# A change to a kernel

A Trainium2 kernel in Tile. Each change is traced through the code before it is run; then its result is given, and at the end why.

## The inputs

From the reference program:

~~~python
D_MODEL = 1024
BATCH = 1
SEQ = 256
DEPTH = 2
MIX_WIDTH = D_MODEL
M_HEADS = 4
M_HEAD_DIM = (MIX_WIDTH // 2) // M_HEADS
M_WIDTH = M_HEADS * M_HEAD_DIM
A_HEADS = 8
A_HEAD_DIM = (MIX_WIDTH - M_WIDTH) // A_HEADS
A_WIDTH = A_HEADS * A_HEAD_DIM
D_FF = 4 * D_MODEL
CONV_WIDTH = 5
M_CHUNK = 64
DILATED_PATTERNS = ((128, 1), (512, 4), (2048, 16))
BAND_BLOCK = 64
ROPE_THETA = 10000.0
NORM_EPS = 1e-6
NEG_INF = -1e30
IN_SPLITS = (M_WIDTH, M_WIDTH, M_WIDTH, M_WIDTH, 2 * M_HEADS, 2 * M_HEADS, A_WIDTH, A_WIDTH, A_WIDTH)
IN_WIDTH = 4 * M_WIDTH + 4 * M_HEADS + 3 * A_WIDTH
MIX_WIDTH_2 = D_MODEL
GM_HEADS = 4
GM_WIDTH = MIX_WIDTH_2 // 2
GM_HEAD_DIM = GM_WIDTH // GM_HEADS
GM_CHUNK = 128
GLA_HEADS = 4
GLA_WIDTH = MIX_WIDTH_2 - GM_WIDTH
GLA_DV = GLA_WIDTH // GLA_HEADS
GLA_KEY_WIDTH = GLA_WIDTH // 2
GLA_DK = GLA_KEY_WIDTH // GLA_HEADS
GLA_GATE_RANK = 16
GLA_TAU = 16.0
GLA_CHUNK = 64
D_FF_2 = 2816
N_EXPERTS = 8
TOP_K = 2
D_FF_EXPERT = 3584
def setup_inputs(seed=0):
    out = dict(first_inputs(seed))
    for name, value in second_inputs(seed + 1).items():
        if name != "x":
            out[name + "_2"] = value
    return out
def setup_inputs(seed=0):
    import zlib
    import numpy as np
    out = dict(_drawn_inputs(seed))
    spreads = {}
    factors = {'gate_i_b': 8.0,
     'head_norm_g': 3.349,
     'gm_ln_g_2': 2.943,
     'gm_ln_b_2': 8.0,
     'gla_ba_2': 3.503}
    for name, (base, spread) in spreads.items():
        noise = np.random.default_rng([zlib.crc32(name.encode()), seed]).standard_normal(out[name].shape)
        drawn = base * np.exp(spread * noise) if base else spread * noise
        out[name] = __import__('jax').numpy.asarray(drawn.astype(out[name].dtype))
    for name, factor in factors.items():
        out[name] = (out[name] * factor).astype(out[name].dtype)
    return out
~~~

## The kernel

This version passes the check below. Parts that the changes do not touch are left out, as marked.

~~~python
from contextlib import ExitStack, contextmanager, nullcontext
import numpy as np
import concourse.bacc as bacc
import concourse.bass as bass
import concourse.tile as tile
from concourse import mybir
from concourse.bass_utils import run_bass_kernel_spmd
F32 = mybir.dt.float32
F32R = mybir.dt.float32r
BF16 = mybir.dt.bfloat16
I32 = mybir.dt.int32
AF = mybir.ActivationFunctionType
OP = mybir.AluOpType
AX = mybir.AxisListType
P = 128
D = 1024
SEQ = 256
BIG = float(2.0 ** 99)
class Env:
    pass
def shape_constants():
    c = {}
# ... lines 23 to 43 left out
    same = (i[:, None] // 64) == (i[None, :] // 64)
# ... lines 45 to 62 left out
RANKS = (-1, 0, 6, 1, 5, 2, 4, 3)
WIN = (1024, 0, 512, 2064, 2576, 3088, 1536)
DENSE = (512, 256, 512, 512, 512, 512)
DENSE_AT = tuple(sum(DENSE[:f]) for f in range(len(DENSE)))
def units(w, rows, cols):
    out = []
    for r, m in rows:
        for c, n in cols:
            b = w[..., r:r + m, c:c + n]
            b = b.reshape(*w.shape[:-2], m // P, P, n)
            out.append(np.moveaxis(b, -3, -2).reshape(*w.shape[:-2], P, m // P * n))
    return np.ascontiguousarray(np.stack(out, axis=-3))
def every(n, step=512):
    return [(i, step) for i in range(0, n, step)]
# ... lines 77 to 124 left out
def setup(nc, tc, I, stack):
    E = Env()
    E.nc, E.tc, E.I = nc, tc, I
    pool = lambda name, bufs=1, **k: stack.enter_context(tc.tile_pool(name=name, bufs=bufs, **k))
    E.cp = pool("cp")
    E.wp = pool("wp")
    E.xp = pool("xp")
    E.ps = pool("ps", 4, space=bass.MemoryType.PSUM)
    E.X = [E.xp.tile([P, D], F32, name=f"X{b}", tag=f"X{b}") for b in range(2)]
    E.xx = E.xp.tile([P, 8, 2, 2, P], F32R, name="xx")
    E.xh, E.xl = (E.xx[:, :, i].rearrange("p k b t -> p b k t") for i in range(2))
    E.yh = E.xp.tile([P, 8, SEQ], F32R, name="yh")
    E.yl = E.xp.tile([P, 8, SEQ], F32R, name="yl")
    E.ident = E.cp.tile([P, P], F32, name="ident")
    nc.scalar.dma_start(E.ident, I["c_ident"])
    E.nhalf = E.cp.tile([P, 8], F32, name="nhalf")
    nc.gpsimd.memset(E.nhalf, -0.5)
    early = E.cp.tile([P, 8], F32, name="early")
    nc.scalar.activation(early, E.nhalf, AF.Square)
    E.uid = E.nraw = 0
    E.st = {}
    E.extra, E.pieces, E.fetched, E.ready = None, 4, [], []
    return E
def mm_tile(E, tag="mm", shape=(P, 512)):
    E.uid += 1
    return E.ps.tile(list(shape), F32, tag=tag, name=f"{tag}{E.uid}")
def raw_tile(E):
    E.uid += 1
    E.nraw += 1
    pool, tag, bufs = (E.extra, "rawx", 3) if E.extra is not None and E.nraw % 7 >= 4 else (E.wp, "raw", 4)
    return pool.tile([P, 4, 512], F32, tag=tag, bufs=bufs, name=f"raw{E.uid}")
def fetch_unit(E, src, k, n):
    raw = raw_tile(E).rearrange("p a b -> p (a b)")[:, 0:k * n]
    E.nc.sync.dma_start(raw, src)
    return raw
def parts_of(E, r, k, n):
    E.uid += 1
    hi = E.wp.tile([P, 4 * 512], F32R, tag="hi", bufs=4, name=f"hi{E.uid}")
    lo = E.wp.tile([P, 4 * 512], F32R, tag="lo", bufs=4, name=f"lo{E.uid}")
    step = max(1, k // E.pieces) * n
    for c in range(0, k * n, step):
        E.last = split_parts(E, r[:, c:c + step], hi[:, c:c + step], lo[:, c:c + step])
    return tuple(x[:, 0:k * n].rearrange("p (k n) -> p k n", k=k) for x in (hi, lo))
def load_unit(E, src, k, n):
    if E.ready:
        return E.ready.pop(0)
    return parts_of(E, E.fetched.pop(0) if E.fetched else fetch_unit(E, src, k, n), k, n)
def in_order(E, yes=True):
    return E.tc.manual_schedule(engines={E.nc.vector.engine, E.nc.scalar.engine}) if yes else nullcontext()
@contextmanager
def behind(E, ins):
    with ExitStack() as s:
        for i in ins:
            s.enter_context(E.tc.issue_after(i.ins))
        yield
def mm3(E, out, ah, al, wh, wl, start, stop):
    nc = E.nc
    nc.tensor.matmul(out, lhsT=ah, rhs=wh, start=start, stop=False)
    nc.tensor.matmul(out, lhsT=ah, rhs=wl, start=False, stop=False)
    nc.tensor.matmul(out, lhsT=al, rhs=wh, start=False, stop=stop)
def project(E, cols, ah, al, tag="acc", nblk=2):
    for _ in project_steps(E, cols, ah, al, tag, nblk):
        pass
def project_steps(E, cols, ah, al, tag="acc", nblk=2, fine=False):
    units = [[load_unit(E, w[u], 4, n) for u in range(2)] for w, n, _ in cols]
    for b in range(nblk):
        outs = []
        for (_, n, evac), un in zip(cols, units):
# ... lines 193 to 201 left out
        if b == 0 and nblk == 2 and not fine:
            yield
            for (_, _, evac), out in zip(cols, outs):
                evac(0, out)
def project_T(E, w, n, evac, tag="acc"):
    nc = E.nc
    units = [load_unit(E, w[u], 4, n) for u in range(2)]
    for j in range(n // P):
        out = mm_tile(E, tag)
        f = slice(P * j, P * j + P)
        for k in range(8):
            wh, wl = (a[:, k % 4, f] for a in units[k // 4])
            nc.tensor.matmul(out, lhsT=wh, rhs=E.xx[:, k].rearrange("p a b t -> p (a b t)"), start=k == 0, stop=False)
            nc.tensor.matmul(out[:, 0:256], lhsT=wl, rhs=E.xh[:, :, k, :], start=False, stop=k == 7)
        evac(j, out[:, 0:256], out[:, 256:512])
def both(E, out, a, b):
    return E.nc.vector.tensor_tensor(out, a, b, op=OP.add)
def split_T(E, src, nchunk, hi, lo, scale=None):
    nc = E.nc
    pt = mm_tile(E)
# ... lines 222 to 226 left out
        nc.vector.tensor_tensor(lo, v, hi.bitcast(F32), op=OP.subtract)
# ... lines 228 to 234 left out
def rsqrt(E, pool, v, n, name):
    E.uid += 1
    r = pool.tile([P, n], F32, tag=name, bufs=2, name=f"{name}{E.uid}")
    E.root = E.nc.gpsimd.tensor_tensor(r, v, E.nhalf[:, 0:n], op=OP.pow)
    return r
def rms_scale(E, pool, x, name):
    nc = E.nc
    E.uid += 1
    sq = pool.tile([P, D], BF16, tag="sq", bufs=1, name=f"sq{E.uid}")
    ss = pool.tile([P, 1], F32, tag="ss", bufs=4, name=f"ss{E.uid}")
    nc.scalar.activation(sq, x, AF.Square, scale=1.0 / 32.0, accum_out=ss)
    v = pool.tile([P, 1], F32, tag="sv", bufs=4, name=f"sv{E.uid}")
    nc.vector.tensor_scalar(v, ss, 1e-6, None, OP.add)
    return rsqrt(E, pool, v, 1, name)
def first_setup(E, pool):
    nc, I = E.nc, E.I
    F = Env()
    F.p = pool
    t = lambda name, shape, dt=F32: pool.tile(list(shape), dt, name=name, tag=name)
# ... lines 254 to 274 left out
def first_constants(E, F):
    nc, I, pool = E.nc, E.I, F.p
    gsel = pool.tile([P, 8], F32, tag="gsel0", name="gsel0")
    mm = pool.tile([P, 512], F32, tag="tmp", bufs=5, name="mm0")
    for dst, src in ((F.rope, "rope"), (F.nbias, "nbias"), (gsel, "gsel"), (mm, "mmask")):
        nc.sync.dma_start(dst, I["c_" + src])
    with behind(E, [E.root]):
        for dst, src in ((F.gsel, gsel), (F.mmask, mm), (F.identr, E.ident)):
            nc.gpsimd.tensor_copy(dst, src)
def rev(a, n):
    return bass.AP(tensor=a.tensor, offset=a.offset + n - 1, ap=[a.ap[0], [-1, n]])
def first_norm(E, F, l, b, r=None):
# ... lines 287 to 291 left out
    for h in range(2):
        E.uid += 1
        u = p.tile([P, 512], F32, tag="tmp", bufs=5, name=f"nx{E.uid}")
# ... lines 295 to 298 left out
def first_layer(E, F, l, then, begin):
    nc, I, p = E.nc, E.I, F.p
    X = E.X
    def t(tag, shape, dt=F32, bufs=1):
        E.uid += 1
        return p.tile(list(shape), dt, tag=tag, bufs=bufs, name=f"{tag}_{E.uid}")
# ... lines 305 to 311 left out
    def ev_v(b, ps):
        nc.scalar.activation(F.va[b][:, :, 0:P], ps.rearrange("p (h d) -> p h d", h=4), AF.Copy)
    yield from project_steps(E, [(w_in(1024), 512, ev_v)], E.xh, E.xl)
    def conv_part(i):
        def evac(j, a, b):
            m = mT[i][:, j, 2:258]
            nc.scalar.activation(m, a, AF.Copy)
            both(E, m, m, b)
        return evac
# ... lines 321 to 339 left out
    def ev_gates(j, a, b):
        nc.scalar.activation(gs, a, AF.Identity, bias=gb)
        both(E, gs, gs, b)
# ... lines 343 to 374 left out
    def ev_rope(i):
        def evac(b, ps):
# ... lines 377 to 380 left out
            uv, wv = u.rearrange("p (h d) -> p h d", d=64), w.rearrange("p (h d) -> p h d", d=64)
            bc = lambda o, n: F.rope[:, b, o:o + n].unsqueeze(1).to_broadcast([P, 8, n])
            nc.vector.tensor_tensor(uv, sv, bc(0, 64), op=OP.mult)
            nc.gpsimd.tensor_tensor(wv[:, :, 0:32], sv[:, :, 32:64], bc(64, 32), op=OP.mult)
# ... lines 385 to 391 left out
    def turn(i, b, u):
        pt = mm_tile(E)
        for c in range(4):
            nc.tensor.transpose(pt[:, c * P:(c + 1) * P], u[:, c * P:(c + 1) * P], E.ident)
        nc.scalar.activation(qkT[i][:, :, P * b:P * b + P], pt.rearrange("p (c t) -> p c t", t=P), AF.Copy)
    conv(0)
    project(E, [(w_in(2064), 512, ev_rope(0))], E.xh, E.xl)
    conv(1)
    av = [t(f"av{b}", [P, 512]) for b in range(2)]
    def ev_av(b, ps):
        nc.scalar.activation(av[b], ps, AF.Copy)
    project(E, [(w_in(2576), 512, ev_rope(1))], E.xh, E.xl)
    project(E, [(w_in(3088), 512, ev_av)], E.xh, E.xl)
# ... lines 405 to 408 left out
    def mlstm_weights(h):
        S = mm_tile(E, "acc")
# ... lines 411 to 414 left out
        for d in range(2):
            W = mm_tile(E)
# ... lines 417 to 421 left out
            e = t("w1", [P, 384], bufs=10)
            cut = 256 if d == 0 else P
            r = 32 * d + h
            nc.scalar.activation(e[:, 0:cut], W[:, 0:cut], AF.Exp, bias=cT[:, 0, r:r + 1])
# ... lines 426 to 429 left out
    def mlstm_out(h, pw):
        for b in range(2):
            N = mm_tile(E, "acc")
            nv = N[:, 0:258].rearrange("p (d f) -> p d f", d=2)
            for d in range(2):
                if d == 0:
                    parts = [(0, pw[0][:, P:256])] if b == 0 else [(0, pw[0][:, 0:P]), (1, pw[0][:, 256:384])]
                else:
                    parts = [(0, pw[1][:, 0:P]), (1, pw[1][:, 256:384])] if b == 0 else [(1, pw[1][:, P:256])]
                for j, (k, a) in enumerate(parts):
                    nc.tensor.matmul(nv[:, d, :], lhsT=a, rhs=F.va[k][:, h, :], start=j == 0, stop=j == len(parts) - 1)
            dn = t("dn", [P, 2], bufs=2)
# ... lines 442 to 448 left out
            junk = t("junk", [P, P], BF16, bufs=2)
            nc.scalar.activation(junk, hh, AF.Square, scale=2.0 / np.sqrt(128.0), accum_out=hs[b][:, h:h + 1])
    att = {}
    def attend(b, h):
        if h == 0:
            att[b] = (mm_tile(E, "acc"), t("al", [P, 8], bufs=2))
        r = 64 * (h % 2)
        ps = mm_tile(E)
        nc.tensor.matmul(ps[:, 0:256], lhsT=qkT[0][r:r + 64, h // 2, P * b:P * b + P], rhs=qkT[1][r:r + 64, h // 2, :],
                         start=True, stop=True)
        e, nm = t("w1", [P, 384], bufs=10)[:, 0:256], t("anm", [P, 1], bufs=4)
        nc.vector.tensor_tensor_reduce(e, ps[:, 0:256], F.nbias[:, b, :], 1.0, BIG, OP.add, OP.min, nm)
        nc.scalar.activation(e, e, AF.Exp, bias=nm, scale=-1.0, accum_out=att[b][1][:, h:h + 1])
        return b, h, ps, e
    def attend_out(b, h, ps, e):
        o = att[b][0]
        for k in range(2):
            nc.tensor.transpose(ps[:, 256 + P * k:256 + P * k + P], e[:, P * k:P * k + P], E.ident)
        eT = t("w1", [P, 384], bufs=10)[:, 0:256]
        nc.scalar.activation(eT, ps[:, 256:512], AF.Copy)
        for k in range(2):
            nc.tensor.matmul(o[:, 64 * h:64 * h + 64], lhsT=eT[:, P * k:P * k + P], rhs=av[k][:, 64 * h:64 * h + 64],
                             start=k == 0, stop=k == 1)
        if h == 7:
            attend_end(b)
    def attend_end(b):
        o, lt = att[b]
        rl = t("arl", [P, 8], bufs=2)
        nc.vector.reciprocal(rl, lt)
        oa = t("tmp", [P, 512], bufs=5)
        nc.vector.tensor_tensor(oa.rearrange("p (h d) -> p h d", d=64), o.rearrange("p (h d) -> p h d", d=64),
                                rl.unsqueeze(2).to_broadcast([P, 8, 64]), op=OP.mult)
        split_T(E, oa, 4, E.yh[:, 4:8, P * b:P * b + P], E.yl[:, 4:8, P * b:P * b + P])
    hg = t("tmp", [P, 512], bufs=5)
    nc.gpsimd.dma_start(hg, I["head_norm_g"][l].partition_broadcast(P))
    ogate = {}
    def ev_o(b, ps):
        mg = t("tmp", [P, 512], bufs=5)
        nc.scalar.activation(mg, ps, AF.Tanh, scale=0.5)
        nc.vector.scalar_tensor_tensor(mg, mg, 1.0, hg, op0=OP.add, op1=OP.mult)
        ogate[b] = mg
# ... lines 490 to 503 left out
    for b in range(2):
        nc.vector.tensor_scalar(hs[b], hs[b], 4e-6, None, OP.add)
        r = rsqrt(E, p, hs[b], 4, "hr")
        for h in range(4):
            s = slice(P * h, P * h + P)
            nc.vector.scalar_tensor_tensor(hm[b][:, s], hm[b][:, s], r[:, h:h + 1], ogate[b][:, s], op0=OP.mult, op1=OP.mult)
        split_T(E, hm[b], 4, E.yh[:, 0:4, P * b:P * b + P], E.yl[:, 0:4, P * b:P * b + P])
    rs2 = []
    def ev_out(b, f, ps):
        s = X[b][:, 512 * f:512 * f + 512]
        nc.vector.tensor_tensor(s, ps, s, op=OP.add)
        if b == 1 and f == 1:
            next(steps)
        split_T(E, s, 4, E.xh[:, b, 4 * f:4 * f + 4, :], E.xl[:, b, 4 * f:4 * f + 4, :], scale=g2[:, 4 * f:4 * f + 4])
        if f == 1:
            r = rms_scale(E, p, X[b], "rs")
            q = t("rq", [P, 1], bufs=2)
            nc.vector.tensor_tensor(q, r, r, op=OP.mult)
            rs2.append(q)
    def up(f, hh, hl):
        def square(ps):
            u = t("tmp", [P, 512], bufs=5)
            nc.scalar.activation(u, ps, AF.Relu)
            nc.vector.tensor_tensor(u, u, u, op=OP.mult)
            return u
        def evac(b, ps):
            split_T(E, square(ps), 4, hh[:, :, P * b:P * b + P], hl[:, :, P * b:P * b + P])
        def evac_T(j, a, b):
            u = t("tmp", [P, 512], bufs=5)[:, 0:256]
            nc.scalar.activation(u, a, AF.Copy)
            both(E, u, u, b)
            nc.vector.scalar_tensor_tensor(u, u, 0.0, u, op0=OP.max, op1=OP.mult)
            split_parts(E, u, hh[:, j, :], hl[:, j, :])
        if f == 0:
            yield from project_steps(E, [(I["w_up"][l, 0:2], 512, evac)], E.xh, E.xl, tag="mm")
        else:
            project_T(E, I["w_up"][l, 2 * f:2 * f + 2], 512, evac_T, tag="mm")
    def ev_down(b, o, ps):
        s = X[b][:, 512 * o:512 * o + 512]
        nc.vector.scalar_tensor_tensor(s, ps, rs2[b], s, op0=OP.mult, op1=OP.add)
        if o == 1:
            if b == 1:
                next(begin())
            then(b)
    steps = ffn(E, up, [512] * 8, lambda f, o: I["w_down"][l, 2 * f + o], ev_down)
    out_project(E, I["w_out"][l], (1, 0), ev_out)
    run(steps)
def run(steps):
    for _ in steps:
        pass
def out_project(E, w, order, evac, loaded=None):
    acc = [[mm_tile(E, "acc") for _ in range(2)] for _ in range(2)]
    units = [[load_unit(E, w[2 * u + f], 4, 512) for f in range(2)] for u in order]
    if loaded is not None:
        loaded()
    for b in range(2):
        s = slice(P * b, P * b + P)
        for i, u in enumerate(order):
            for f in range(2):
                wh, wl = units[i][f]
                for c in range(4):
                    k = 4 * u + c
                    mm3(E, acc[b][f], E.yh[:, k, s], E.yl[:, k, s], wh[:, c, :], wl[:, c, :],
                        i == 0 and c == 0, i == 1 and c == 3)
        for f in range(2):
            evac(b, f, acc[b][f])
def ffn(E, up, widths, w_down, evac, nblk=2):
    ng = len(widths)
    parts = [(E.yh[:, 4 * i:4 * i + 4, 0:P * nblk], E.yl[:, 4 * i:4 * i + 4, 0:P * nblk]) for i in range(2)]
    yield from up(0, *parts[0])
    acc = None
    for f in range(ng):
        if f + 1 < ng:
            run(up(f + 1, *parts[(f + 1) % 2]))
        if acc is None:
            acc = [[mm_tile(E, "acc") for _ in range(2)] for _ in range(nblk)]
        if f == ng - 2:
            continue
        last = f == ng - 1
        todo = [f - 1, f] if last else [f]
        units = {}
        for g in todo:
# ... lines 586 to 588 left out
        if not last:
            order.sort(key=lambda v: v[2])
        for b, g, o in order:
            (wh, wl), (hh, hl) = units[g][o], parts[g % 2]
            nch, s = widths[g] // P, slice(P * b, P * b + P)
            for c in range(nch):
                mm3(E, acc[b][o], hh[:, c, s], hl[:, c, s], wh[:, c, :], wl[:, c, :],
                    g == 0 and c == 0, g == ng - 1 and c == nch - 1)
            if g == ng - 1:
                evac(b, o, acc[b][o])
def first_end(E, F, b):
    nc, p = E.nc, F.p
    if b == 0:
        F.fg = p.tile([P, D], F32, name="fg", tag="qT")
        nc.gpsimd.dma_start(F.fg, E.I["final_g"][0].partition_broadcast(P))
    r = rms_scale(E, p, E.X[b], "rs")
    nc.vector.scalar_tensor_tensor(E.X[b], E.X[b], r, F.fg, op0=OP.mult, op1=OP.mult)
    split_X(E, b)
ALPHA = float(4.0 ** 0.25)
NEXP = 8
FE = 3584
def second_setup(E, pool):
    nc, I = E.nc, E.I
    G = Env()
    G.p = pool
    def tmp():
        E.uid += 1
        return pool.tile([P, 512], F32, tag="tmp", bufs=4, name=f"tmp{E.uid}")
    G.tmp = tmp
    G.tri = pool.tile([P, 6, P], F32, name="tri")
    G.csel = pool.tile([P, 2], F32, name="csel")
# ... lines 620 to 622 left out
def router_setup(E, G):
    nc, I, pool = E.nc, E.I, G.p
    t = lambda name, shape: pool.tile(list(shape), F32, name=name)
    G.slot, G.before, col = t("slot", [P, P]), t("before", [P, 8, 8]), t("scol", [P, 2, 8])
    G.lg, G.sel = ([t(f"{n}{b}", [P, 8]) for b in range(2)] for n in ("lg", "sel"))
    G.rw, G.rsum, part = t("rw", [P, 2, 8, 8]), t("rsum", [P, 16]), t("rpart", [P, 2, 8])
    G.lp, G.xT = {}, {}
    nc.gpsimd.dma_start(G.slot, I["c_slot"])
# ... lines 631 to 633 left out
    for a in (1, 0):
        nc.gpsimd.tensor_tensor(G.rw[:, a], G.rw[:, 0], col[:, a, :].unsqueeze(2).to_broadcast([P, 8, 8]), op=OP.mult)
    nc.vector.tensor_reduce(part, G.rw.rearrange("p a c e -> p a e c"), axis=AX.X, op=OP.add)
    ps = mm_tile(E)
    nc.tensor.matmul(ps[:, 0:16], lhsT=G.tri[:, 5, :], rhs=part.rearrange("p a e -> p (a e)"), start=True, stop=True)
    nc.vector.tensor_scalar(G.rsum[:, 0:8], ps[:, 0:8], -1.0, None, OP.mult)
    nc.vector.tensor_copy(G.rsum[:, 8:16], ps[:, 8:16])
def halves(x):
    return [x[:, 512 * h:512 * h + 512] for h in range(2)]
def half_stats(E, p, h, b):
    if h == 0:
        E.uid += 1
        E.st[b] = p.tile([P, 2, 6], F32, tag="bst", bufs=2, name=f"bst{E.uid}")
    E.nc.vector.bn_stats(E.st[b][:, h, :], halves(E.X[b])[h])
def deep_norm(E, p, b, f, g, bias, summed=None, stats=None):
    for h, s in enumerate(halves(E.X[b])):
        E.nc.vector.scalar_tensor_tensor(s, s, ALPHA, f[h], op0=OP.mult, op1=OP.add)
        if summed is not None:
            summed(b, h)
        half_stats(E, p, h, b)
    mean, r = norm_halves(E, p, b, g, bias)
    if stats is not None:
        stats(b, mean, r)
def norm_halves(E, p, b, g, bias, done=None):
    nc = E.nc
    E.uid += 1
    mv = p.tile([P, 2], F32, tag="bmv", bufs=2, name=f"bmv{E.uid}")
    v = p.tile([P, 1], F32, tag="bv", bufs=2, name=f"bv{E.uid}")
# ... lines 662 to 664 left out
    g, bias, half = halves(g), halves(bias), halves(E.X[b])
    for h, s in enumerate(half):
        nc.vector.scalar_tensor_tensor(s, s, mv[:, 0:1], g[h], op0=OP.subtract, op1=OP.mult)
    for h, s in enumerate(half):
        nc.vector.scalar_tensor_tensor(s, s, r, bias[h], op0=OP.mult, op1=OP.add)
        if done is not None:
            done(b, h)
    return mv[:, 0:1], r
def split_X(E, b):
    for h in range(2):
        split_T(E, E.X[b][:, 512 * h:512 * h + 512], 4, E.xh[:, b, 4 * h:4 * h + 4, :], E.xl[:, b, 4 * h:4 * h + 4, :])
def mixer(E, l, place, then, begin=None, out_loaded=None, **norm):
    nc, I = E.nc, E.I
    X = E.X
    def t(tag, shape, dt=F32, bufs=1):
        E.uid += 1
        return p.tile(list(shape), dt, tag=tag, bufs=bufs, name=f"{tag}_{E.uid}")
    w_in = lambda c: I["w_in_2"][l, c // 256:c // 256 + 2]
    first = project_steps(E, [(w_in(512), 512, lambda b, ps: ev_gv(b, ps)), (w_in(1536), 512, lambda b, ps: ev_v(b, ps))],
                          E.xh, E.xl)
    next(first)
    yield
    G, p = place()
# ... lines 688 to 697 left out
    for c in range(1, 4):
        nc.gpsimd.memset(qz[c], 0.0)
    sg = t("sg", [P, 4, SEQ])
    gm = {}
    def ev_gv(b, ps):
        w = G.tmp()
        nc.scalar.activation(w, ps, AF.Gelu)
        bst, mv, v = t("gst", [P, 4, 6], bufs=2), t("gmv", [P, 4, 2], bufs=2), t("gvv", [P, 4], bufs=2)
# ... lines 706 to 710 left out
        for h in range(4):
            s = slice(P * h, P * h + P)
            nc.vector.tensor_scalar(w[:, s], w[:, s], mv[:, h, 0:1], r[:, h:h + 1], OP.subtract, OP.mult)
        nc.vector.tensor_tensor(w, w, lg, op=OP.mult)
        nc.vector.tensor_tensor(w, w, lb, op=OP.add)
        gm[b] = w
    gv = [t(f"gv{b}", [P, 512]) for b in range(2)]
    def ev_v(b, ps):
        nc.scalar.activation(gv[b], ps, AF.Copy)
    run(first)
    aT = t("aT", [17, SEQ])
    nc.vector.memset(aT, 1.0)
    def ev_alr(j, a, b):
        nc.scalar.activation(aT[0:16, :], a[0:16], AF.Copy)
        both(E, aT[0:16, :], aT[0:16, :], b[0:16])
    project_T(E, I["w_alr"][l], P, ev_alr)
    gg = [t(f"gg{b}", [P, 512]) for b in range(2)]
    def ev_g(b, ps):
        w = G.tmp()
        nc.scalar.activation(w, ps, AF.Tanh, scale=0.5)
        nc.vector.scalar_tensor_tensor(gg[b], w, 1.0, ps, op0=OP.add, op1=OP.mult)
        nc.gpsimd.tensor_tensor(gg[b], gg[b], ng, op=OP.mult)
# ... lines 733 to 735 left out
    for b in range(2):
        nc.tensor.matmul(z[:, 256 * b:256 * b + 256], lhsT=aT[:, P * b:P * b + P], rhs=wa2, start=True, stop=True)
    la = G.tmp()
    nc.scalar.activation(la, z, AF.Abs)
    nc.scalar.activation(la, la, AF.Exp, scale=-1.0)
    nc.scalar.activation(la, la, AF.Ln, bias=1.0)
    nc.vector.scalar_tensor_tensor(la, z, 0.0, la, op0=OP.min, op1=OP.subtract)
    run(steps)
    for b in range(2):
# ... lines 745 to 758 left out
    ep, en, es, dc = t("ep", [P, 2, 256]), t("en", [P, 2, 256]), t("es", [P, 2, 256]), t("dc", [P, 2, 4])
    flat = lambda a: a.rearrange("p b f -> p (b f)")
    nc.scalar.activation(flat(ep), cum, AF.Exp)
    nc.scalar.activation(flat(en), cum, AF.Exp, scale=-1.0)
    nc.scalar.activation(flat(es), rest, AF.Exp)
    nc.scalar.activation(dc, dcp[:, 0:8].rearrange("p (q c) -> p q c", q=2), AF.Exp)
# ... lines 765 to 768 left out
    def ev_qk(b, ps):
# ... lines 770 to 774 left out
        for c in range(2):
            nc.tensor.transpose(pt[:, c * P:c * P + P], q[:, c * P:c * P + P], E.ident)
            nc.tensor.transpose(pt[:, 256 + c * P:256 + c * P + P], k[:, c * P:c * P + P], E.ident)
        nc.scalar.activation(qT[b], pt[:, 0:256].rearrange("p (c t) -> p c t", c=2), AF.Copy)
        nc.scalar.activation(kT[b], pt[:, 256:512].rearrange("p (c t) -> p c t", c=2), AF.Copy)
        for j in range(2):
            if 2 * b + j:
# ... lines 782 to 791 left out
    for c in range(3):
# ... lines 793 to 797 left out
        for q in range(2):
            for j in range(2):
                s = slice(64 * j, 64 * j + 64)
                own = kv[s, 256 * q + P * j:256 * q + P * j + P]
                if c == 0:
                    nc.vector.tensor_copy(st[1][s, q, :], own)
                else:
                    nc.vector.scalar_tensor_tensor(st[c + 1][s, q, :], st[c][s, q, :], dc[s, q, c:c + 1], own,
                                                   op0=OP.mult, op1=OP.add)
    def ev_gu(j, a, b):
        u = G.tmp()[:, 0:256]
        nc.scalar.activation(u, a, AF.Copy)
        both(E, u, u, b)
        nc.scalar.activation(u, u, AF.Gelu)
        nc.vector.tensor_tensor(u, u, sg[:, j, :], op=OP.mult)
        split_parts(E, u, E.yh[:, j, :], E.yl[:, j, :])
    project_T(E, w_in(0), 512, ev_gu)
    for b in range(2):
        ow = [mm_tile(E) for _ in range(2)]
        o = []
        for h in range(4):
# ... lines 819 to 826 left out
            o.append(ov)
        ss, ob = t("oss", [P, 4], bufs=2), G.tmp()
        for h in range(4):
            junk = t("junk", [P, P], BF16)
            nc.scalar.activation(junk, o[h], AF.Square, scale=2.0 / np.sqrt(128.0), accum_out=ss[:, h:h + 1])
        nc.vector.tensor_scalar(ss, ss, 4e-6, None, OP.add)
        r = rsqrt(E, p, ss, 4, "or")
        for h in range(4):
            s = slice(P * h, P * h + P)
            nc.vector.scalar_tensor_tensor(ob[:, s], o[h], r[:, h:h + 1], gg[b][:, s], op0=OP.mult, op1=OP.mult)
        split_T(E, ob, 4, E.yh[:, 4:8, P * b:P * b + P], E.yl[:, 4:8, P * b:P * b + P])
    parts = [{}, {}]
    def ev_out(b, f, ps):
        parts[b][f] = ps
        if f == 1:
            if b == 1 and begin is not None:
                next(begin())
            with in_order(E, b == 1 and begin is None):
                deep_norm(E, G.p, b, [parts[b][0], parts[b][1]], mg, mb, **norm)
                then(b)
    out_project(E, I["w_out_2"][l], (0, 1), ev_out, out_loaded)
def split_parts(E, v, hi, lo):
    a = E.nc.scalar.activation(hi, v, AF.Copy)
    return a, E.nc.vector.tensor_tensor(lo, v, hi.bitcast(F32), op=OP.subtract)
def norm_rows(E, p, l, c, tag="row8", bufs=1):
    E.uid += 1
    row = p.tile([P, 2048], F32, tag=tag, bufs=bufs, name=f"rows{E.uid}")
    E.nc.gpsimd.dma_start(row, E.I["srow"][l, c:c + 2048].partition_broadcast(P))
    return row[:, 0:1024], row[:, 1024:2048]
def swiglu_up(E, p, wg, wu, n, ah, al, nblk, hh, hl):
    nc = E.nc
    sg = {}
    def ev_gate(b, ps):
        E.uid += 1
        sg[b] = p.tile([P, 512], F32, tag="tmp", bufs=4, name=f"sg{E.uid}")
        nc.scalar.activation(sg[b][:, 0:n], ps, AF.Silu)
    def ev_up(b, ps):
        u = sg[b]
        nc.vector.tensor_tensor(u[:, 0:n], u[:, 0:n], ps, op=OP.mult)
        s = slice(P * b, P * b + P)
        split_T(E, u, n // P, hh[:, 0:n // P, s], hl[:, 0:n // P, s])
    yield from project_steps(E, [(wg, n, ev_gate), (wu, n, ev_up)], ah, al, tag="mm", nblk=nblk)
def swiglu_up_T(E, p, wg, wu, n, hh, hl):
    nc = E.nc
    sg = {}
    def tmp():
        E.uid += 1
        return p.tile([P, 512], F32, tag="tmp", bufs=4, name=f"wide{E.uid}")
    def ev_gate(j, a, b):
        if j % 2 == 0:
            sg[j // 2] = tmp().rearrange("p (c t) -> p c t", c=2)
        u = sg[j // 2][:, j % 2, :]
        nc.scalar.activation(u, a, AF.Copy)
        both(E, u, u, b)
        nc.scalar.activation(u, u, AF.Silu)
    def ev_up(j, a, b):
        if j % 2 == 0:
            sg["u"] = tmp().rearrange("p (c t) -> p c t", c=2)
        u, g = sg["u"][:, j % 2, :], sg[j // 2][:, j % 2, :]
        nc.scalar.activation(u, a, AF.Copy)
        both(E, u, u, b)
        nc.vector.tensor_tensor(u, g, u, op=OP.mult)
        split_parts(E, u, hh[:, j, :], hl[:, j, :])
    project_T(E, wg, n, ev_gate, tag="mm")
    project_T(E, wu, n, ev_up, tag="mm")
def dense_ffn(E, G, l, i, then, begin):
    I, p = E.I, G.p
    g, b_ = norm_rows(E, p, l, 3584)
    widths = list(DENSE)
    def at(k, f):
        u = 2 * widths[:f].count(widths[f])
        return I[k if widths[f] == 512 else k + "_s"][i, u:u + 2]
    def up(f, hh, hl):
        w = (at("ffn_w_gate_2", f), at("ffn_w_up_2", f), widths[f])
        if f == 0:
            yield from swiglu_up(E, p, *w, E.xh, E.xl, 2, hh, hl)
        else:
            swiglu_up_T(E, p, *w, hh, hl)
    parts = [{}, {}]
    def ev(b, o, ps):
        parts[b][o] = ps
        if o == 1:
            if b == 1:
                next(begin())
            deep_norm(E, p, b, [parts[b][0], parts[b][1]], g, b_)
            then(b)
    yield from ffn(E, up, widths, lambda f, o: at("ffn_w_down_2", f)[o], ev)
def route_half(E, G, b, h):
    nc = E.nc
    xT = G.tmp().rearrange("p (c t) -> p c t", t=P)
    pt = mm_tile(E)
    for c in range(4):
        nc.tensor.transpose(pt[:, c * P:(c + 1) * P], E.X[b][:, 512 * h + c * P:512 * h + (c + 1) * P], E.ident)
    nc.scalar.activation(xT, pt.rearrange("p (c t) -> p c t", t=P), AF.Copy)
    G.xT[h] = xT
    if h == 1:
        G.lp[b] = mm_tile(E)
        for k in range(8):
            nc.tensor.matmul(G.lp[b][:, 0:8], lhsT=G.xT[k // 4][:, k % 4, :], rhs=G.rw[:, 0, k, :], start=k == 0, stop=k == 7)
def route(E, G, b, mean, r):
    nc = E.nc
    def t(tag, shape, bufs=1):
        E.uid += 1
        return G.p.tile(list(shape), F32, tag=tag, bufs=bufs, name=f"{tag}_{E.uid}")
# ... lines 931 to 937 left out
    nc.vector.tensor_tensor(eq, eq, G.before, op=OP.mult)
# ... lines 939 to 941 left out
def moe_start(E, G, p, i):
    t = lambda n, shape, dt=F32: p.tile(list(shape), dt, tag=n, name=n)
    for n in ("th", "tl"):
        setattr(G, n, [t(f"{n}{b}", [P, D], F32R) for b in range(2)])
    G.by_expert, G.by_place = t("by_expert", [P, 8, 8]), t("by_place", [P, 8, 8])
    G.gate, G.pos = G.by_expert[:, 4:6], G.by_expert[:, 0:2]
    G.mx, G.ex = t("mx", [P, 2]), t("ex", [P, 2, 8])
    G.pick0 = t("pick0", [P, 2, P], F32R)
    E.extra, E.nraw = p, 3
    w = (E.I["exp_w_gate_2"][i, 0], E.I["exp_w_up_2"][i, 0])
    E.fetched = [fetch_unit(E, a[u], 4, 512) for a in w for u in range(2)]
    few = t("few_c", [P, P + 16])
    E.nc.gpsimd.dma_start(few, E.I["c_few"])
    G.off, G.fold = few[:, 0:P], t("fold", [P, P], F32R)
    G.ranks, G.index = few[:, P:P + 8], few[:, P + 8:P + 16]
    E.nc.gpsimd.memset(G.fold[:, 0:64].bitcast(F32), 0.0)
    E.nc.gpsimd.tensor_copy(G.fold[:, 64:P], E.ident[:, 0:64])
def pick(E, G, out, b, e):
    return E.nc.vector.tensor_scalar(out, G.slot, G.pos[:, b, e:e + 1], G.sel[b][:, e:e + 1], OP.is_equal, OP.mult)
def first_gather(E, G, b, picked):
    nc = E.nc
    for x, hi, lo in zip(halves(E.X[b]), halves(G.th[b]), halves(G.tl[b])):
        split_parts(E, x, hi, lo)
    pp = mm_tile(E)
    for a in range(b + 1):
        nc.tensor.matmul(pp[:, 0:8], lhsT=G.tri[:, 4 if a == b else 5, :], rhs=G.sel[a], start=a == 0, stop=a == b)
    nc.vector.tensor_copy(G.pos[:, b, :], pp[:, 0:8])
    pick(E, G, G.pick0[:, b, :], b, 0)
    if b == 1:
        for a in range(2):
# ... lines 972 to 974 left out
    if b == 0:
        zero = E.xh[:, 1, 0:4, :]
        nc.gpsimd.memset(zero.bitcast(F32), 0.0)
        G.xp = [mm_tile(E, "acc") for _ in range(2)]
        for xp in G.xp:
            nc.tensor.matmul(xp, lhsT=zero[:, 0, :], rhs=zero, start=True, stop=False)
    for h, xp in enumerate(G.xp):
        for c in range(4):
            k = 4 * h + c
            for x in (G.th[b], G.tl[b]):
                nc.tensor.matmul(xp[:, P * c:P * c + P], lhsT=x[:, P * k:P * k + P], rhs=G.pick0[:, b, :],
                                 start=False, stop=b == 1 and c == 3 and x is G.tl[1])
        if b == 1:
            d = slice(4 * h, 4 * h + 4)
# ... lines 989 to 992 left out
def moe(E, G, p, l, i, out):
    nc, tc, I = E.nc, E.tc, E.I
    X = E.X
    def t(tag, shape, dt=F32, bufs=1):
        E.uid += 1
        return p.tile(list(shape), dt, tag=tag, bufs=bufs, name=f"{tag}_{E.uid}")
    slot, lg, sel, th, tl = G.slot, G.lg, G.sel, G.th, G.tl
    gate, pos, place = G.gate, G.pos, G.by_place
    room = G.p.tile([P, 16, P], F32R, tag="row8", name="room")
    picked = room[:, 0:8].rearrange("p (a b) s -> p a b s", b=2)
    def counts():
# ... lines 1004 to 1008 left out
        nc.vector.tensor_copy(num, cp[:, 0:8])
        gt, eq = (G.tmp()[:, 0:64].rearrange("p (a b) -> p a b", b=8) for _ in range(2))
        prod = G.tmp().rearrange("p (r a b) -> p r a b", a=8, b=8)
        other, this = num.unsqueeze(1).to_broadcast([P, 8, 8]), num.unsqueeze(2).to_broadcast([P, 8, 8])
        nc.vector.tensor_tensor(gt, other, this, op=OP.is_gt)
        nc.vector.tensor_tensor(eq, other, this, op=OP.is_equal)
        nc.vector.tensor_tensor(eq, eq, G.before, op=OP.mult)
# ... lines 1016 to 1023 left out
        nc.vector.tensor_copy(own[:, 7, :], G.index)
        by = lambda r0, r1: (prod[:, 0:r1 - r0], gt.unsqueeze(1).to_broadcast([P, r1 - r0, 8, 8]),
                             own[:, r0:r1, :].unsqueeze(2).to_broadcast([P, r1 - r0, 8, 8]))
        def placed(r0, r1):
            o, a, v = by(r0, r1)
            nc.vector.tensor_tensor(o, a, v, op=OP.mult)
            nc.vector.tensor_reduce(place[:, r0:r1, :], o, axis=AX.X, op=OP.add)
# ... lines 1031 to 1042 left out
        placed(4, 6)
        values = lambda a, engines, top: nc.values_load_multi_w_load_instructions(a, engines=engines, min_val=0, max_val=top)[1]
        return (nc.values_load(most_i[0:1, 0:1], min_val=0, max_val=SEQ), values(ints[0:1, 0, :], {nc.tensor.engine}, 1),
                values(ints[0:1, 1, :], {nc.sync.engine}, NEXP - 1))
    picks = {0: (G.pick0, picked[:, 2])}
    small = index = None
    def places(e):
        s = t("places", [P, P])
        nc.vector.scalar_tensor_tensor(s, G.off, place[:, 6, e:e + 1], slot, op0=OP.mult, op1=OP.add)
        return s
    def pick_all(e, out):
        at = places(e)
        for b in range(2):
            nc.vector.tensor_scalar(out[:, b, :], at, place[:, b, e:e + 1], place[:, 2 + b, e:e + 1], OP.is_equal, OP.mult)
    def pick_next(e):
        picks[e] = picked[:, e % 2], picked[:, 2 + e % 2]
        pick_all(e, picks[e][0])
    def gather(e, h):
        d = slice(4 * h, 4 * h + 4)
        for part, out in ((th, E.xh), (tl, E.xl)):
            xp = mm_tile(E)
            for c in range(4):
                k = 4 * h + c
                for b in range(2):
                    nc.tensor.matmul(xp[:, P * c:P * c + P], lhsT=part[b][:, P * k:P * k + P], rhs=picks[e][0][:, b, :],
                                     start=b == 0, stop=b == 1)
            nc.scalar.activation(out[:, e % 2, d, :], xp.rearrange("p (c s) -> p c s", c=4), AF.Copy)
    both_x = [E.yl[:, :, P:SEQ], room[:, 8:16]]
    def beside(e):
        for i, x in enumerate((E.xl, E.xh)):
            nc.scalar.activation(both_x[e % 2][:, :, 64 * i:64 * i + 64], x[:, e % 2, :, 0:64], AF.Copy)
    def turn(e):
        own, turned = picks[e]
        if e == 0:
            pick_all(e, own)
        pt = mm_tile(E)
        for b in range(2):
            nc.tensor.transpose(pt[:, P * b:P * b + P], own[:, b, :].bitcast(F32), E.ident)
        for b in range(2):
            nc.tensor.matmul(pt[:, 256:257], lhsT=own[:, b, :].bitcast(F32), rhs=place[:, 4 + b, e:e + 1],
                             start=b == 0, stop=b == 1)
        nc.scalar.activation(turned, pt[:, 0:256].rearrange("p (b s) -> p b s", b=2), AF.Copy)
        nc.scalar.activation(weight[:, e % 2:e % 2 + 1], pt[:, 256:257], AF.Copy)
    weight = t("weight", [P, 2])
    hidden = [(E.yh[:, 4 * j:4 * j + 4, 0:P], E.yl[:, 4 * j:4 * j + 4, 0:P], E.yh[:, 4 * j:4 * j + 4, 64:64 + P])
              for j in range(2)]
    tokens = [(E.xh[:, j], E.xl[:, j], both_x[j]) for j in range(2)]
    ys = {}
    y_first = [t(f"y{o}", [P, 512]) for o in range(2)]
    nf = FE // 512
    turns = []
    for e in range(0, NEXP, 2):
        turns += [(e, 0)] + [(e + j, f + 1 - j) for f in range(nf - 1) for j in range(2)] + [(e + 1, nf - 1)]
    last = nf * NEXP - 1
    def product(out, a, k0, unit, start, stop, few_too, more=None):
        def all_of(small):
            for c in range(4):
                k, wh, wl = k0 + c, unit[0][:, c, :], unit[1][:, c, :]
                f, l = start and c == 0, stop and c == 3
                if small:
                    nc.tensor.matmul(out, lhsT=a[2][:, k, :], rhs=wh, start=f, stop=False)
                    nc.tensor.matmul(out, lhsT=a[2][:, k, :], rhs=wl, start=False, stop=l)
                else:
                    mm3(E, out, a[0][:, k, :], a[1][:, k, :], wh, wl, f, l)
        if few_too is None:
            return all_of(False)
        with tc.If(few_too > 0) as cmp:
            all_of(True)
            if more is not None:
                more()
        with cmp.Else():
            all_of(False)
    raws, w = {}, {}
    def fetch(e, f, k, u):
        src = I[("exp_w_gate_2", "exp_w_up_2", "exp_w_down_2")[k]][i]
        src = src[0, 2 * f + u] if e == 0 else src[bass.ds(index[e], 1), 2 * f + u].rearrange("o p f -> p (o f)")
        return fetch_unit(E, src, 4, 512)
    def high(n, k, u):
        e, f = turns[n]
        raws[n, k, u] = E.fetched.pop(0) if E.fetched else fetch(e, f, k, u)
        E.uid += 1
        w[n, k, u] = [E.wp.tile([P, 4, 512], F32R, tag=x, bufs=4, name=f"{x}{E.uid}") for x in ("hi", "lo")]
        nc.scalar.activation(w[n, k, u][0].rearrange("p k n -> p (k n)"), raws[n, k, u], AF.Copy)
    def low(n, k, u):
        hi, lo = (x.rearrange("p k n -> p (k n)") for x in w[n, k, u])
        return nc.vector.tensor_tensor(lo, raws.pop((n, k, u)), hi.bitcast(F32), op=OP.subtract)
    FIRST = 2
    state = {}
    def up(n, k):
        e = turns[n][0]
        known = small[e] if n >= FIRST else None
        state[n, k] = ps = mm_tile(E)
        for u in range(2):
            product(ps, tokens[e % 2], 4 * u, w.pop((n, k, u)), u == 0, u == 1, known)
    def low_rows(n, k):
        if n < FIRST:
            return
        state[n, k, "low"] = r = G.tmp().bitcast(F32R)
        nc.scalar.activation(r, state[n, k], AF.Copy)
    def folds(n):
        for k in range(2):
            nc.tensor.matmul(state[n, k], lhsT=G.fold, rhs=state.pop((n, k, "low")), start=False, stop=True, skip_group_check=True)
    def activate(n):
        pg, pu = state.pop((n, 0)), state.pop((n, 1))
        u = G.tmp()
        nc.scalar.activation(u, pg, AF.Silu)
        nc.vector.tensor_tensor(u, u, pu, op=OP.mult)
        state[n] = u
    def turn_hidden(n):
        hh, hl, _ = hidden[n % 2]
        split_T(E, state.pop(n), 4, hh, hl)
    def beside_hidden(n):
        _, hl, both = hidden[n % 2]
        if n >= FIRST:
            nc.scalar.activation(both[:, :, 64:P], hl[:, :, 64:P], AF.Copy)
    def combine(e, o):
        s = slice(512 * o, 512 * o + 512)
        for b in range(2):
            c = mm_tile(E)
            for a in (e - 1, e):
                nc.tensor.matmul(c, lhsT=picks[a][1][:, b, :].bitcast(F32), rhs=ys[a, o], start=a < e, stop=a == e)
            nc.vector.tensor_tensor(X[b][:, s], c, X[b][:, s], op=OP.add)
    def finish(o):
        combine(NEXP - 1, o)
        for b in range(2):
            half_stats(E, G.p, o, b)
    accs = {}
    ahead, between = {}, {}
    at = {g: n for n, g in enumerate(turns)}
    for e in range(NEXP):
        todo = lambda n, f, *a, of=ahead: of.setdefault(n, []).append((f, a))
        if e:
            n = at[e - 2, nf - 1] - 1 if e > 1 else 0
            todo(n, pick_next, e)
            n += e > 1
            todo(n, gather, e, 0)
            todo(n, gather, e, 1, of=between)
            todo(n, beside, e, of=between)
        todo(at[e, 1], turn, e)
        if e % 2 and e + 1 < NEXP:
            n = at[e, nf - 1] + 1
            todo(n, combine, e, 0)
            todo(n, combine, e, 1, of=between)
    def some(n):
        e, f = turns[n]
        nxt, nxt2 = n + 1 <= last, n + 2 <= last
        known = small[e] if n >= FIRST else None
        fold = nxt and n + 1 >= FIRST
        both = fold and n >= FIRST and turns[n + 1][0] == e
        def down(o):
            product(acc[o], hidden[n % 2], 0, w.pop((n, 2, o)), f == 0, f == nf - 1, known,
                    (lambda: folds(n + 1)) if both and o == 1 else None)
        def down_end(o):
            if f == nf - 1:
                ys[e, o] = y_first[o] if e % 2 == 0 else G.tmp()
                nc.scalar.activation(ys[e, o], acc[o], AF.Copy, scale=weight[:, e % 2:e % 2 + 1])
        if f == 0:
            accs[e] = [mm_tile(E, "acc") for _ in range(2)]
        acc = accs[e]
        if nxt:
            high(n + 1, 1, 1)
            low(n + 1, 1, 1)
            up(n + 1, 0)
        high(n, 2, 0)
        if nxt:
            low_rows(n + 1, 0)
        turn_hidden(n)
        high(n, 2, 1)
        low(n, 2, 0)
        beside_hidden(n)
        if nxt:
            up(n + 1, 1)
        low(n, 2, 1)
        if nxt2:
            high(n + 2, 0, 0)
        if nxt:
            low_rows(n + 1, 1)
        for g, a in ahead.get(n, ()):
            g(*a)
        if nxt2:
            low(n + 2, 0, 0)
            high(n + 2, 0, 1)
        down(0)
        down_end(0)
        for g, a in between.get(n, ()):
            g(*a)
        if nxt2:
            low(n + 2, 0, 1)
            high(n + 2, 1, 0)
        down(1)
        if fold and not both:
            with tc.If(small[turns[n + 1][0]] > 0):
                folds(n + 1)
        if nxt2:
            low(n + 2, 1, 0)
        if nxt:
            activate(n + 1)
        if n == last:
            finish(0)
        down_end(1)
    with behind(E, G.last):
        for k in range(2):
            for u in range(2):
                if E.ready:
                    w[0, k, u] = E.ready.pop(0)
                else:
                    high(0, k, u)
                    after = low(0, k, u)
    for k in range(2):
        up(0, k)
    E.fetched = [fetch(*turns[n], k, u) for n, k, u in
                 ((1, 0, 0), (1, 0, 1), (1, 1, 0), (1, 1, 1), (0, 2, 0), (0, 2, 1))]
# ... lines 1255 to 1268 left out
    E.extra = None
    with tc.If(count > P):
        moe_rest(E, G, p, i, pos, sel, gate, th, tl, picked)
    for b in range(2):
        norm_halves(E, G.p, b, g, b_, lambda b, h: nc.sync.dma_start(
            out[P * b:P * b + P, 512 * h:512 * h + 512], halves(X[b])[h]))
def moe_rest(E, G, p, i, pos, sel, gate, th, tl, picked):
    nc, tc, I, X = E.nc, E.tc, E.I, E.X
    def t(tag, shape, bufs=1, dt=F32):
        E.uid += 1
        return p.tile(list(shape), dt, tag=tag, bufs=bufs, name=f"r{tag}_{E.uid}")
    cur = t("cur", [P, 6, 8])
    nc.vector.tensor_scalar(cur[:, 0:2, :], pos, float(P), None, OP.subtract)
    for b in range(2):
        nc.vector.tensor_copy(cur[:, 2 + b, :], sel[b])
    nc.vector.tensor_copy(cur[:, 4:6, :], gate)
    def unit(w, e, j):
        raw = raw_tile(E)
        nc.sync.dma_start(raw.rearrange("p a b -> p (a b)"), w[bass.ds(e, 1), j].rearrange("o p f -> p (o f)"))
        return raw
    with tc.For_i(0, NEXP, 1) as e:
        pick, pickT = picked[:, 0], picked[:, 1]
        pt = mm_tile(E)
        for b in range(2):
            nc.vector.tensor_scalar(pick[:, b, :], G.slot, cur[:, b, 0:1], cur[:, 2 + b, 0:1], OP.is_equal, OP.mult)
            nc.tensor.transpose(pt[:, P * b:P * b + P], pick[:, b, :].bitcast(F32), E.ident)
        nc.vector.tensor_copy(pickT, pt[:, 0:256].rearrange("p (b s) -> p b s", b=2))
        xg = raw_tile(E)[:, 0:2, :].rearrange("p a (c s) -> p (a c) s", s=P)
        for h in range(2):
            xp = mm_tile(E)
            for c in range(4):
                k = 4 * h + c
                for j, x in enumerate((th[0], tl[0], th[1], tl[1])):
                    nc.tensor.matmul(xp[:, P * c:P * c + P], lhsT=x[:, P * k:P * k + P], rhs=pick[:, j // 2, :],
                                     start=j == 0, stop=j == 3)
            nc.vector.tensor_copy(xg[:, 4 * h:4 * h + 4, :], xp.rearrange("p (c s) -> p c s", c=4))
        y = [mm_tile(E, "acc") for _ in range(2)]
        for f in range(7):
            ps = []
            for w in ("exp_w_gate_2", "exp_w_up_2"):
                o = mm_tile(E)
                for u in range(2):
                    raw = unit(I[w][i], e, 2 * f + u)
                    for c in range(4):
                        nc.tensor.matmul(o, lhsT=xg[:, 4 * u + c, :], rhs=raw[:, c, :],
                                         start=u == 0 and c == 0, stop=u == 1 and c == 3)
                ps.append(o)
            hid, hT = G.tmp(), G.tmp().rearrange("p (c t) -> p c t", t=P)
            nc.scalar.activation(hid, ps[0], AF.Silu)
            nc.vector.tensor_tensor(hid, hid, ps[1], op=OP.mult)
# ... lines 1319 to 1322 left out
            for o in range(2):
                raw = unit(I["exp_w_down_2"][i], e, 2 * f + o)
                for c in range(4):
                    nc.tensor.matmul(y[o], lhsT=hT[:, c, :], rhs=raw[:, c, :],
                                     start=f == 0 and c == 0, stop=f == 6 and c == 3)
        ys = G.tmp()
        for o in range(2):
            s = slice(512 * o, 512 * o + 512)
            nc.vector.tensor_copy(ys, y[o])
            for b in range(2):
                c = mm_tile(E)
                nc.tensor.matmul(c, lhsT=pickT[:, b, :].bitcast(F32), rhs=ys, start=True, stop=True)
                nc.vector.scalar_tensor_tensor(X[b][:, s], c, cur[:, 4 + b, 0:1], X[b][:, s],
                                               op0=OP.mult, op1=OP.add)
# ... lines 1337 to 1339 left out
    for b in range(2):
        for h, x in enumerate(halves(X[b])):
            nc.vector.bn_stats(E.st[b][:, h, :], x)
def body(nc, tc, I, out):
    with ExitStack() as stack:
        E = setup(nc, tc, I, stack)
# ... lines 1346 to 1348 left out
        with tc.tile_pool(name="first", bufs=1) as p:
            F = first_setup(E, p)
            mixers = [mixer(E, 0, lambda: (G, p), lambda b: split_X(E, b), lambda: dense), None]
            layers = [first_layer(E, F, 0, lambda b: first_norm(E, F, 1, b), lambda: layers[1]),
                      first_layer(E, F, 1, lambda b: first_end(E, F, b), lambda: mixers[0])]
            scaled, last = first_norm(E, F, 0, 0)
            unit = lambda: E.ready.append(parts_of(E, E.fetched.pop(0), 4, 512))
            with behind(E, scaled):
                unit()
# ... lines 1358 to 1364 left out
        with ExitStack() as rest:
            G = second_setup(E, rest.enter_context(tc.tile_pool(name="second", bufs=1)))
            own = rest.enter_context(ExitStack())
            p = own.enter_context(tc.tile_pool(name="mixers", bufs=1))
            def experts_pool():
                own.close()
                G.q = rest.enter_context(tc.tile_pool(name="experts", bufs=1))
                moe_start(E, G, G.q, 0)
            def split_next():
                E.ready.append(parts_of(E, E.fetched.pop(0), 4, 512))
            def half(b, h):
                if b == 1 and h == 0:
                    split_next()
                route_half(E, G, b, h)
            mixers[1] = mixer(E, 1, lambda: (G, p), lambda b: first_gather(E, G, b, split_next), out_loaded=experts_pool,
                              summed=half, stats=lambda b, mean, r: route(E, G, b, mean, r))
            dense = dense_ffn(E, G, 0, 0, lambda b: split_X(E, b), lambda: mixers[1])
            run(mixers[0])
            router_setup(E, G)
# ... lines 1384 to 1386 left out
def kernel(**inputs):
    ins = lay_out(inputs)
    nc = bacc.Bacc("TRN2", target_bir_lowering=False, num_devices=1)
    I = {k: nc.dram_tensor(f"in_{k}_dram", v.shape, mybir.dt.from_np(v.dtype), kind="ExternalInput").ap()
         for k, v in ins.items()}
    out = nc.dram_tensor("out_0_dram", (SEQ, D), F32, kind="ExternalOutput").ap()
    with tile.TileContext(nc) as tc:
        body(nc, tc, I, out)
    if not nc.is_finalized():
        nc.finalize()
    r = run_bass_kernel_spmd(nc, [{f"in_{k}_dram": v for k, v in ins.items()}], core_ids=[0])
    return r.results[0]["out_0_dram"].reshape(1, SEQ, D)
~~~

## The check

Each version is built for the chip and then run in the instruction-level simulator with its race detector on. The run must end, and the outputs must be finite and agree with the reference within bounds. A version can fail by a data race, a semaphore race, a deadlock, NaN or inf, wrong values, a read of memory that it has not written, or a refusal by the build. The simulator fills memory that was never written with NaN and refuses most reads of bytes that still belong to an earlier tile. Tile gives a tile its slot at its first write; tiles of one tag take their slots in the order in which the code first writes them, while other ready work may be reordered; a deadlock over slots is found when the kernel is built.

## Change 1, to the kernel above

~~~diff
--- before.py
+++ after.py
@@ -1088,7 +1088,8 @@
               for j in range(2)]
     tokens = [(E.xh[:, j], E.xl[:, j], both_x[j]) for j in range(2)]
     ys = {}
-    y_first = [t(f"y{o}", [P, 512]) for o in range(2)]
+    part = lambda n: t(n, [P, 512], F32R).rearrange("p (c f) -> p c f", c=8)
+    y_first = [[part("y0"), E.yh[:, :, 64 + P:SEQ]], [part("y1"), part("y1_lo")]]
     nf = FE // 512
     turns = []
     for e in range(0, NEXP, 2):
@@ -1160,7 +1161,9 @@
         for b in range(2):
             c = mm_tile(E)
             for a in (e - 1, e):
-                nc.tensor.matmul(c, lhsT=picks[a][1][:, b, :].bitcast(F32), rhs=ys[a, o], start=a < e, stop=a == e)
+                for part in ys[a, o]:
+                    nc.tensor.matmul(c, lhsT=picks[a][1][:, b, :], rhs=part, start=part is ys[e - 1, o][0],
+                                     stop=part is ys[e, o][1])
             nc.vector.tensor_tensor(X[b][:, s], c, X[b][:, s], op=OP.add)
     def finish(o):
         combine(NEXP - 1, o)
@@ -1194,8 +1197,11 @@
                     (lambda: folds(n + 1)) if both and o == 1 else None)
         def down_end(o):
             if f == nf - 1:
-                ys[e, o] = y_first[o] if e % 2 == 0 else G.tmp()
-                nc.scalar.activation(ys[e, o], acc[o], AF.Copy, scale=weight[:, e % 2:e % 2 + 1])
+                ys[e, o] = hi, lo = y_first[o] if e % 2 == 0 else [
+                    G.tmp().bitcast(F32R).rearrange("p (c f) -> p c f", c=8) for _ in range(2)]
+                g, y = weight[:, e % 2:e % 2 + 1], acc[o].rearrange("p (c f) -> p c f", c=8)
+                nc.scalar.activation(hi, y, AF.Copy, scale=g)
+                nc.vector.scalar_tensor_tensor(lo, y, g, hi.bitcast(F32), op0=OP.mult, op1=OP.subtract)
         if f == 0:
             accs[e] = [mm_tile(E, "acc") for _ in range(2)]
         acc = accs[e]
~~~

### Trace

1. The diff, hunk by hunk.
- Hunk 1: `y_first` becomes two hi/lo pairs, each part viewed as `[P, 8, 64]` F32R. The tags `y0`, `y1` and the new `y1_lo` sit in pool `experts` with bufs=1. The lo part of o=0 is the view `E.yh[:, :, 64 + P:SEQ]`, columns 192:256.
- Hunk 2: `combine` issues four matmuls into `c` (PSUM tag `mm`) instead of two. Both operands are now F32R, and the start and stop flags come from identity tests.
- Hunk 3: `down_end` takes two `tmp` tiles (bufs=4) per o for odd experts. ScalarE writes `hi`; a new VectorE instruction writes `lo` from `acc[o]`.

2. Does the `E.yh` view overlap `hidden`? `hidden[j]` uses `E.yh[..., 0:P]`, `E.yl[..., 0:P]` and `E.yh[..., 64:64 + P]`, so columns 0:192 of `yh`. `beside_hidden` writes `both[:, :, 64:P]`, which is `yh` columns 128:192. `both_x[0]` is `E.yl[:, :, P:SEQ]`, another tile. Columns 192:256 are therefore untouched by the printed `moe` code. The shape is 8 × 64 = 512 per partition, in the same `(c f)` order as `y`. `down_end(0)` of an even expert writes all of it before `combine` reads it.

3. Lifetime of `y_first`. `turns` for the pair (0,1): n=0 is (0,0), n=1..12 alternate (0,f+1) and (1,f), n=13 is (1,6). So at[0,6]=11 and at[1,6]=13. `combine(1,0)` is in `ahead[14]`, `combine(1,1)` in `between[14]`. Expert 2 rewrites `y_first` at n=25, after those reads in program order on the same tiles. The last pair has at[6,6]=53 and `last`=55; `finish(0)` follows `down_end(0)` of turn 55.

4. Flags in `combine`. The loop name `part` is local to `combine`, so the lambda of hunk 1 is unaffected. `ys[e - 1, o][0]` is the list element that the loop yields first, so start is set once; stop falls on `ys[e, o][1]`. The sum is pickT(e-1)·(hi+lo) + pickT(e)·(hi+lo). `turned` holds 0/1 values written by ScalarE into the F32R tile `room`, so rounding does not alter it. `c` has its own bank, one group.

5. Operand legality. The new `scalar_tensor_tensor` has one PSUM tensor input `y`, an SBUF pointer scalar `g` and SBUF `hi`, all from partition 0. The Trainium skill (PSUM — Partial Sum Buffer) allows one PSUM tensor input on VectorE, and warns that ScalarE and VectorE reads of one bank collide. Here VectorE reads `hi`, which the ScalarE copy writes, so it waits for that copy to finish. The value is y·g − hi, the residue. An F32R output from VectorE through a strided view has the form of `lo` in `split_parts`; the matmul `rhs` is a 3-D view with runs of 64 elements and 512 columns. SBUF grows by `y1_lo`, 2 KiB per partition; the total cannot be formed, since `route` and `counts` are partly left out.

6. Do four `tmp` slots suffice at an odd expert's end? First writes in turn n=13 (e=1, f=6, next turn (2,0), so `both` is false and `fold` true), in code order:
- entering: `u13` from `activate(13)` is live.
- `low_rows(14, 0)` writes r0: 2 live.
- `turn_hidden(13)` reads `u13`, which frees it: 1 live.
- `low_rows(14, 1)` writes r1: 2 live.
- `ahead[13]`: for e=3, n = at[1,6] − 1 = 12 for `pick_next`, then 13 for `gather(3, 0)`; these take `mm` and `places`, no `tmp`.
- `down_end(0)` writes hi0 and lo0: r0, r1, hi0, lo0 fill all 4.
- `folds(14)` under `tc.If` follows `down(1)` and reads r0 and r1. It needs no `tmp` slot, so both are freed: 2 live.
- `activate(14)` writes `u14`: 3 live.
- `down_end(1)` writes hi1: 4 live (hi0, lo0, u14, hi1). Then lo1 needs a fifth slot.

7. Which release can lo1 get? hi0 and lo0 are last read by `combine(1, 0)` in `ahead[14]`; `u14` by `turn_hidden(14)`; hi1 by lo1's own instruction and `combine(1, 1)`. In code order, `low_rows(15, 0)` writes a `tmp` tile before `turn_hidden(14)`, and by the tag rule that write comes after lo1's. Reordering of other ready work is allowed, so each release is tested.

8. Release of `u14`. `turn_hidden(14)` calls `split_T`, which takes `pt = mm_tile(E)` and reads `u14` into it; the reading lines are left out, while the printed lines show `pt` as the first tile taken. In code order `up(15, 0)` writes an `mm` tile before `pt`. It needs `w[15, 0, u]` (split in turn 13) and a free `mm` slot, but no `tmp` tile. `state[14, k]` are freed by `activate(14)`, so `mm` has room: `state[15, 0]` and `pt` take 2 of 4. `pt` depends on `u14` only, not on `low_rows(15, 0)`. So the scheduler can run `up(15, 0)` and the transposes while lo1 waits, which frees `u14` for lo1.

9. A block boundary could forbid that move. `up(15, 0)` has `known = small[e]` as 15 ≥ FIRST, so `product` wraps it in `with tc.If(few_too > 0)`. An If block is scheduled as a unit, and instructions outside it are not interleaved with it. lo1's instruction stands before that If in code, `turn_hidden(14)` and `combine(1, 0)` after it. If straight-line code between Ifs is scheduled on its own, the section from the `folds` If to the `up(15, 0)` If holds `low`, `activate(14)`, `down_end(1)`, `high(15, 1, 1)`, `low(15, 1, 1)`, and none of these frees a slot. The `mm` order also pins `pt` behind the If's first write, so the transposes cannot be pulled ahead of it. Step 8 therefore holds only if lo1's VectorE instruction can sink below the If. The Trainium skill does not say whether it can.

10. Continuing on the favourable reading. After lo1 takes `u14`'s slot the live set is hi0, lo0, hi1, lo1. `low_rows(15, 0)` needs a slot, so `combine(1, 0)` must run first. Its `c` tiles come after `state[15, 1]` in `mm` order, behind the If of `up(15, 1)`. With `pt` freed there is `mm` room, so it could run, but `low_rows(15, 0)` would have to sink below a second If. In the passing version the peak is y0, u14, y1, r0 = 4, and no write ever waits on a release across an If. The last turn is mild: n=55 has no `low_rows`, giving hi0, lo0, hi1, lo1 = 4.

11. Weighing. Values, flags, aliasing and operands close in steps 2 to 5. The `tmp` count reaches five at lo1 in turn 13 and again at `low_rows(15, 0)`, with every release behind a conditional block that code order places later. Escape needs two instructions moved across If units. The forecast is a slot deadlock found at build time.

Verdict before the run: it deadlocks (chance of passing: 20 in 100).

### Result

The version deadlocked.

~~~text
DeadlockException: Deadlock detected!
Tile tmp1558_12831 (needed by I-12832, InstActivation from kernel.py::1142) is waiting for a slot of tag 'tmp' of pool 'second' (bufs=4); all of that tag's slots are held by tmp1542_12711, tmp1543_12712, tmp1549_12771, tmp1550_12772.
Tile mm1567_12904 (needed by I-12905, InstMatmult from kernel.py::1165) is waiting for a slot of tag 'mm' of pool 'ps' (bufs=4); all of that tag's slots are held by mm1555_12783, mm1559_12833, mm1562_12847, mm1566_12898.
Tile raw1582_13045 (needed by I-13046, InstDMACopy from kernel.py::158) is waiting for a slot of tag 'rawx' of pool 'experts' (bufs=3); all of that tag's slots are held by raw1556_12826, raw1560_12840, raw1578_13031.
If the tiles on a line above must be live at the same time, raise bufs= for their tag or give some of them another tag.
  line 1399, in kernel: with tile.TileContext(nc) as tc:
~~~

## Trying a fix

Step 10 found it: `tmp1558` is `low_rows(15, 0)`; `tmp1542`, `tmp1543`, `tmp1549` and `tmp1550` are hi0, lo0, hi1, lo1. `mm1567` is `combine(1, 0)`'s second `c`. The repair must free hi0 and lo0 before turn 14, without adding SBUF.

~~~diff
--- before.py
+++ after.py
@@ -1185,5 +1185,5 @@
         if e % 2 and e + 1 < NEXP:
             n = at[e, nf - 1] + 1
-            todo(n, combine, e, 0)
+            todo(n - 1, combine, e, 0, of=between)
             todo(n, combine, e, 1, of=between)
     def some(n):
~~~

With `combine(1, 0)` directly after `down_end(0)` in turn 13, `tmp` holds r0, r1, hi0, lo0, then falls to two. Later u14, hi1, lo1 and r0 make four, and `turn_hidden(14)` frees u14 before r1. In `mm`, the two states of turn 14 leave two slots for the `c` tiles. The last pair keeps its order. The remaining risk is a slip the deadlock hid. Chance of passing: 82 in 100.

The patched version passed the check.

The run confirms that moving one call, `combine(e, 0)`, into `between` of the odd expert's last turn cures the deadlock and that nothing hidden behind it fails; the patched version was not run on a chip. All of the change stays; only the old place of that product is given up. "must free hi0 and lo0 before turn 14" is too strict: by the slot count, freeing them before `low_rows(15, 0)`, within turn 14, would do, though that order was not run. Fewer `tmp` tiles in `down_end` would be another place to mend.

## Why change 1 failed

A slot returns only after its tile's last access, and the last reader may itself need a slot of another tag. Here the reader's PSUM tile waits in `mm`, whose held tiles include gate and up sums that are read again only after the blocked copy. Before the change, `down_end` took one `tmp` tile per `o`, which left the copy a slot.

On a chip. The build stops while the instructions are being ordered, so no program exists and nothing reaches a chip.

The trace in hindsight. The verdict and the shortage were right, the blocking mechanism was not: steps 9 to 11 leaned on `tc.If` boundaries, while the message shows a wait through `mm`. Step 10 decided it with its live set and its need for `combine(1, 0)` first. Its words "With `pt` freed there is `mm` room, so it could run" fail, since the message shows `pt` still held and `mm` full. Step 9's doubt is settled: lo1 did get a slot, as step 8 argued. Step 11's "Escape needs two instructions moved across If units" names the wrong obstacle, as `mm` tiles written in and after the If of `up(15, 1)` already hold slots while the earlier copy waits. The four `mm` tiles held are `state[15, 0]`, `pt`, `state[15, 1]` and the first `c` of `combine(1, 0)`. What keeps the readers of `pt` and of that `c` behind the blocked copy is not printed: lines of `split_T` and the lines that call `some` are left out. Step 10's four live tiles in turn 55 are an overcount, since `finish(0)` reads hi0 and lo0 before `down_end(1)` writes hi1 and lo1 in code order; this does not touch the verdict. The patched version keeps `y1_lo` and both lo parts of odd experts, so space sufficed.

To carry over. When a change makes long-lived results take more tiles of a shared tag, count live tiles of that tag at every first write up to their last reader. Then check that this reader can get its own slots in other tags without depending on the waiting write.
